# A change to a kernel

A Trainium2 kernel in raw Bass. Each change is traced through the code before it is run; then its result is given, and at the end why.

## The inputs

From the reference program:

~~~python
D_MODEL = 1024
BATCH = 1
SEQ = 1024
DEPTH = 1
DEC_BATCH = 8
DEC_SEQ = 1
PAST_LEN = 2048
PAGE_SIZE = 128
N_HEADS = 8
KV_HEADS = 2
HEADS_PER_GROUP = N_HEADS // KV_HEADS
HEAD_DIM = 64
Q_DIM = N_HEADS * HEAD_DIM
KV_DIM = KV_HEADS * HEAD_DIM
CMP_LEN = 32
CMP_STRIDE = 16
CMP_HID = 2 * HEAD_DIM
SEL_LEN = 64
N_SEL_BLOCKS = 16
WINDOW = 512
Q_BLOCK = 128
GM_GROUPS = 4
GM_CHUNK = 128
GM_DIM = D_MODEL // 2
GM_GROUP_DIM = GM_DIM // GM_GROUPS
D_FF = -(-8 * D_MODEL // (3 * 256)) * 256
PLE_DIM = 256
N_BUCKETS = 32
MAX_DISTANCE = 128
EPS = 1e-6
NEG_INF = -1e30
FORCE_SCORE = 1e6
IN_DIM = Q_DIM + 6 * KV_DIM + 3 * N_HEADS + 2 * GM_DIM + 2 * D_MODEL
kernel_name = 'nsa_gmlp_parallel_hybrid_step'
~~~

The reference program's inputs, by name, type and shape:

~~~text
x_prompt: float32 [1, 1024, 1024]
x_sample: float32 [8, 1, 1024]
cache_cmp_kv: float32 [1, 160, 128, 2, 2, 64]
cache_slc_kv: float32 [1, 160, 128, 2, 2, 64]
state_win_kv: float32 [1, 8, 512, 2, 2, 64]
page_table: int32 [8, 16]
p_prompt: float32 [1, 1, 1024, 256]
p_sample: float32 [1, 8, 1, 256]
rel_bias: float32 [32, 8]
ln_mix_pre: float32 [1, 1024]
w_in: float32 [1, 1024, 4376]
cmp_pe_k: float32 [1, 32, 64]
cmp_w1_k: float32 [1, 2048, 128]
cmp_w2_k: float32 [1, 128, 64]
cmp_pe_v: float32 [1, 32, 64]
cmp_w1_v: float32 [1, 2048, 128]
cmp_w2_v: float32 [1, 128, 64]
gm_ln_g: float32 [1, 512]
gm_ln_b: float32 [1, 512]
gm_ws: float32 [1, 4, 128, 128]
gm_bs: float32 [1, 4, 128]
w_branch_nsa: float32 [1, 512, 1024]
w_branch_gm: float32 [1, 512, 1024]
w_out: float32 [1, 1024, 1024]
ln_mix_post: float32 [1, 1024]
ln_ffn_pre: float32 [1, 1024]
w_ffn_gate: float32 [1, 1024, 2816]
w_ffn_up: float32 [1, 1024, 2816]
w_ffn_down: float32 [1, 2816, 1024]
ln_ffn_post: float32 [1, 1024]
w_ple: float32 [1, 256, 1024]
w_ple_gate: float32 [1, 1024, 1024]
ln_ple_post: float32 [1, 1024]
~~~

## The kernel

This version passes the check below. Parts that the changes do not touch are left out, as marked.

~~~python
import itertools
from contextlib import ExitStack
import concourse.bass as bass
from concourse import mybir
F32 = mybir.dt.float32
F32R = mybir.dt.float32r
I32 = mybir.dt.int32
ALU = mybir.AluOpType
ACT = mybir.ActivationFunctionType
AX = mybir.AxisListType.X
P = 128
D = 1024
T = 1024
B = 8
N = T + B
# ... lines 16 to 35 left out
OH_ALL = OH_SLC + 2048
def tokens(ap):
    return ap.rearrange("p (n w) -> p n w", n=NT)
def chunks(ap, n):
    return ap.rearrange("p (c t) -> p c t", c=n)
class Core:
    pass
class Stage:
    def __init__(self, k, name):
        self.k, self.name, self.stack, self.mine = k, name, ExitStack(), []
    def __enter__(self):
        self.stack.__enter__()
        return self
    def sems(self, names):
        new = [self.k.nc.alloc_semaphore(f"{self.name}_{n}") for n in names.split()]
        self.mine += new
        return new
    def psum(self, what, shape):
        return self.stack.enter_context(self.k.nc.psum_tensor(f"{self.name}_{what}", shape, F32))
    def block(self):
        return self.stack.enter_context(self.k.nc.Block())
    def __exit__(self, *a):
        self.stack.__exit__(*a)
        self.k.used += self.mine
def build(nc, g, out, scratch, kept):
    with ExitStack() as ctx:
        k = Core()
        k.nc, k.g, k.out, k.scratch, k.kept = nc, g, out, scratch, kept
        def sb(name, shape, dt=F32):
            return ctx.enter_context(nc.sbuf_tensor(name, shape, dt))
        base = -(-nc.sbuf_base // 32) * 32
        sizes = {"X": DC * N, "H": DC * N, "Z": 21360, "W": 2048, "CW": 4096, "E": 5632}
        sb("slab", [P, sum(sizes.values()) + 8])
        start, at = {}, base
        for n, words in sizes.items():
            start[n] = at
            at += 4 * words
        def place(name, region, shape, dt=F32, skip=0):
            return nc.alloc_sbuf_tensor_at(name, shape, dt, offset=start[region] + 4 * skip)
        k.X = place("X", "X", [P, DC, N])
        k.HL = place("HL", "X", [P, DC, N], F32R)
        k.Hr = place("Hr", "H", [P, DC * N])
        k.HH = place("HH", "H", [P, DC, N], F32R)
        k.Z = place("Z", "Z", [P, 21360])
        k.AH = place("AH", "Z", [P, FP, N], F32R)
        k.AL = place("AL", "Z", [P, FP, N], F32R, FP * N)
        k.XL = place("XL", "Z", [P, DC, N], F32R)
        k.W = place("W", "W", [P, 2, DC, P])
        k.CW = place("CW", "CW", [P, 4096])
        k.WS = place("WS", "CW", [P, 2, 2, DC, P], F32R)
        k.E = place("E", "E", [P, 5632])
        k.WB = place("WB", "E", [P, 2, 4, P], F32R, 4 * N)
        k.BH = place("BH", "Z", [P, 4, N], F32R, 8 * N)
        k.OGL = place("OGL", "Z", [P, 4, N], F32R, 13104)
        k.ONL = place("ONL", "Z", [P, 4, N], F32R, 17232)
        k.first_in = ctx.enter_context(nc.semaphore("first_in"))
        k.R1 = sb("R1", [P, N])
        k.ident = sb("ident", [P, P])
        k.ones = sb("ones", [P, P])
        k.gains = sb("gains", [P, 5, DC])
# ... lines 96 to 101 stand in the diff
        k.tiny = sb("tiny", [P, 16])
        k.tiny2 = sb("tiny2", [P, 8])
        k.KCS = sb("KCS", [P, 3, HD], F32R)
        k.KH = place("KH", "W", [P, 2, 2, T], F32R)
        k.KL = place("KL", "W", [P, 2, T], F32R, 4096)
        k.QT = place("QT", "H", [P, 2, 2, 2, P], F32R, 7168)
        k.QZ = sb("QZ", [P, 2, 2, 2, P], F32R)
        k.kvtok = k.Z[:, 0:9 * KV].rearrange("p (t f) -> p t f", f=KV)
        o = 9 * KV
        k.Q = chunks(k.Z[:, o:o + 4 * N], 4)
        k.KT3 = chunks(k.Z[:, o + 3 * N:o + 6 * N], 3)
        o += 4 * N
        k.KT = chunks(k.Z[:, o:o + 2 * N], 2)
        o += 2 * N
        k.OG = chunks(k.Z[:, o:o + 4 * N], 4)
        o += 4 * N
        k.ON = chunks(k.Z[:, o:o + 4 * N], 4)
        k.ONr = k.Z[:, o:o + 4 * N]
        k.XA = chunks(k.Z[:, o - 4 * N:o + 4 * N], 8)
        k.MT = chunks(k.Z[:, 0:8 * N], 8)
        k.MX = chunks(k.Z[:, 8 * N:16 * N], 8)
        k.F = chunks(k.Z[:, 2 * FP * N:(2 * FP + 8) * N], 8)
        k.sq = chunks(k.E[:, 2 * N:4 * N], 2)
        k.ssq = k.E[:, 4 * N:5 * N]
        k.wfull = [ctx.enter_context(nc.semaphore(f"weights_full_{i}")) for i in range(2)]
        k.wcount = [0, 0]
        k.vtok = k.E[:, 0:9 * GM].rearrange("p (t f) -> p t f", f=GM)
        k.KC = k.E[:, 0:9 * P].rearrange("p (b n) -> p b n", b=9)
        k.VC = k.E[:, 9 * P:18 * P].rearrange("p (b n) -> p b n", b=9)
        k.cmp_past = [k.ONr[:, 0:4096], k.Hr[:, 0:4096]]
        k.w1 = k.CW[:].rearrange("p (kv c m) -> p kv c m", kv=2, c=16)
        k.cmp_gathered = [ctx.enter_context(nc.semaphore(f"cmp_gathered_{i}")) for i in range(2)]
        k.w1_in = ctx.enter_context(nc.semaphore("w1_in"))
        k.kv_stored = ctx.enter_context(nc.semaphore("kv_stored"))
        xr = k.X[:].rearrange("p c t -> p (c t)")
        k.past = [x[:, 4096 * i:4096 * (i + 1)] for x in (xr, k.Hr) for i in range(2)]
        k.gathered = [ctx.enter_context(nc.semaphore(f"gathered_{i}")) for i in range(4)]
        k.NB = k.E[:, 2304:4352].rearrange("p (h j) -> p h j", h=H)
        k.BC = k.E[:, 4352:5304].rearrange("p (h m) -> p h m", h=H)
        k.WM = sb("WM", [P, P])
        k.att_in = ctx.enter_context(nc.semaphore("att_in"))
        k.rows_stored = ctx.enter_context(nc.semaphore("rows_stored"))
        k.prompt_in = ctx.enter_context(nc.semaphore("prompt_in"))
        k.used = []
        load_x(k)
        project(k)
        compress(k)
        forget_semaphores(k)
        sample_attention(k)
        prompt_attention(k)
        forget_semaphores(k)
        merge(k)
        out_projection(k)
        ffn(k)
        ple(k)
        store_y(k)
def load_x(k):
    nc, g = k.nc, k.g
    with Stage(k, "load") as st:
        xtok = k.Z[:, 0:9 * D].rearrange("p (t f) -> p t f", f=D)
        ps = st.psum("ps", [P, 3, 1024])
        tb = st.psum("tb", [P, 2, 512])
        x_in = st.sems(" ".join(f"x_in_{t}" for t in range(9)))
        gains_turned, gains_out, near_in, repeated, row_done, row_out, pid_done, eye_in, const_in, ones_set, transposed, copied_even, copied_odd, rel_in, rel_sub, pid_in, pid_mul, squared = st.sems(
# ... lines 166 to 275 left out
class SquareSum:
    def __init__(self, k, st):
        self.k = k
        self.go, self.squared, self.summed = st.sems("ssq_go ssq_squared ssq_summed")
# ... lines 280 to 292 left out
def norm_stage(k, name, src, residual=None, onto=None, spill=False, known=False):
    nc = k.nc
    with Stage(k, name) as st:
        ps = st.psum("ps", [P, NT, 512])
        squared, summed, mean, inverse, root, scaled, added_pool, added, spilled = st.sems(
# ... lines 298 to 306 left out
        def _(sp):
            if spill:
                sp.dma_start(k.kept, k.X[:].rearrange("p c t -> p (c t)")).then_inc(spilled, 16)
# ... lines 310 to 364 left out
class NormSplit:
    def __init__(self, k, st, gain, rstd):
        self.k, self.gain, self.rstd = k, gain, rstd
        self.scaled, self.hi_done, self.lo_done = st.sems("h_scaled h_hi h_lo")
# ... lines 369 to 388 left out
class GainSplit:
    def __init__(self, k, st, gain, src):
        self.k, self.gain, self.src = k, gain, src
        self.hi_done, self.lo_done = st.sems("h_hi h_lo")
# ... lines 393 to 412 left out
class RowRoot:
    def __init__(self, k, st, name):
        self.k = k
        self.rs = k.tiny[:, 0:9]
        self.cleared, self.mean, self.inverse, self.rooted = st.sems(" ".join(f"{name}_{x}" for x in ("cleared", "mean", "inverse", "rooted")))
    def clear(self, dve):
        self.k.nc.vector.memset(self.rs[:, TT:TT + 1], 1.0).then_inc(self.cleared, 1)
    def vector(self, dve, ps):
        nc = self.k.nc
        dve.wait_ge(self.cleared, 1)
# ... lines 423 to 451 left out
def project(k):
    nc, g, out, w = k.nc, k.g, k.out, k.g["w_in"]
    NG = 4
    with Stage(k, "proj") as st:
        acc = st.psum("acc", [P, 2, NT, 512])
        tp = st.psum("tp", [P, 2, 512])
        mm_done, acc_free, acted, tr_done, tp_free, hi_done, split_done, split_half, inverse, rooted, spilled, samples_copied = st.sems(
            "mm_done acc_free acted tr_done tp_free hi_done split_done split_half inverse rooted spilled samples_copied")
        gm_in, w_turned, w_masked, stats, norm, v_ready, biased, gated, smp_t, smp, v_stored = st.sems(
            "gm_in w_turned w_masked stats norm v_ready biased gated smp_t smp v_stored")
# ... lines 462 to 496 left out
        def _(sp):
            sp.dma_start(k.kept, k.Z[:, 13104:21360]).then_inc(spilled, 16)
# ... lines 499 to 684 left out
        def _(dve):
# ... lines 686 to 757 left out
            for u in range(at["q", 0], len(users)):
# ... lines 759 to 762 left out
                if users[u] == ("gm", 1):
                    dve.wait_ge(smp_t, 1)
                    for q in range(NG):
                        nc.vector.tensor_scalar(vs[:, q, :], tp[:, 1, q * B:(q + 1) * B], w00[:, q:q + 1], bs[:, q, 0:1],
                                                ALU.mult, ALU.add).then_inc(biased, 1)
                    dve.wait_ge(biased, NG)
# ... lines 769 to 782 left out
        to = k.E[:, 2048 * i:2048 * (i + 1)].rearrange("p (s r d) -> p s r d", s=2, r=16)
# ... lines 784 to 787 left out
def compress(k):
    nc, g = k.nc, k.g
    with Stage(k, "cmp") as st:
# ... lines 791 to 793 left out
        regrouped_k, regrouped_v, w2_in, w2_cleared, pe_copied, tr_done, tp_copied, pre_done, silu_done, kv_done, kv_copied, vc_cleared = st.sems(
# ... lines 795 to 944 left out
def sample_attention(k):
    nc, g = k.nc, k.g
    R = B * H
    with Stage(k, "smp") as st:
# ... lines 949 to 951 left out
        win_in = st.sems(" ".join(f"win_in_{j}" for j in range(4)))
        nb_in, cmp_set, bc_set, edge, keys_hi, keys_lo, keys_lo1, before_in, cleared, placed, qs_placed, q_ready, wide, gate_rows, gp_turned, group_out, scored_cmp, negated, exped_cmp, inverted_cmp, scaled, turned_cmp, turned_out, imp1, imp1_out, imp, imp_out, ranked, spread, mask_out, gates_done, gates_out, new_done, new_out = st.sems(
            "nb_in cmp_set bc_set edge keys_hi keys_lo keys_lo1 before_in cleared placed qs_placed q_ready wide gate_rows gp_turned group_out scored_cmp negated exped_cmp inverted_cmp scaled turned_cmp turned_out "
            "imp1 imp1_out imp imp_out ranked spread mask_out gates_done gates_out new_done new_out")
        win_done, turned, act_copied, dve_copied, self_done, scored, minimum, win_min, exped, selves, totals, pv_done, o_part, o_turned, o_done, zeroed = st.sems(
            "win_done turned act_copied dve_copied self_done scored minimum win_min exped selves totals pv_done o_part o_turned o_done zeroed")
# ... lines 958 to 973 left out
        on = [k.ONr[:, N * i:N * i + 1024] for i in range(4)]
# ... lines 975 to 988 left out
        before = on[1][0:R, 592:856]
# ... lines 990 to 1007 left out
        copied = {"act": act_copied, "dve": dve_copied}
# ... lines 1009 to 1013 left out
        def _(sp):
# ... lines 1015 to 1017 left out
            for b in range(B):
                if b == 4:
                    sp.wait_ge(pv_done, 1)
# ... lines 1021 to 1028 left out
        def _(pool):
            gather_past(k, pool, 3)
            for b in range(4, B):
                pool.wait_ge(pv_done, 1)
# ... lines 1033 to 1038 left out
            pool.wait_ge(pv_done, 2)
# ... lines 1040 to 1051 left out
        def _(pe):
# ... lines 1053 to 1098 left out
            def values(i, x):
# ... lines 1100 to 1108 left out
                if x == 3:
                    last.then_inc(pv_done, 1)
# ... lines 1111 to 1126 left out
            pe.wait_ge(q_ready, 2)
# ... lines 1128 to 1185 left out
        def _(act):
            def copy(dst, src):
                return nc.scalar.activation(dst, src, ACT.Copy)
            def keys_here(i, some):
                for q, j in some:
                    if copier[("keys", i, q, j)][0] == "act":
                        copy_keys(act, copy, act_copied, i, q, j)
            act.wait_ge(cleared, 2)
            for i in range(2):
                own = slice(i * HD, (i + 1) * HD)
                nc.scalar.activation(QM[own, :, 4 * i:4 * i + 4], k.Q[own, :, T:N].rearrange("p c b -> p b c"), ACT.Copy,
                                     scale=-1.0).then_inc(q_ready, 1)
# ... lines 1198 to 1232 left out
        def _(dve):
# ... lines 1234 to 1240 left out
            nc.vector.memset(padded, 0.0).then_inc(cleared, 1)
            nc.vector.memset(GP4, 0.0).then_inc(cleared, 1)
            dve.wait_ge(k.sel_in, 7 * 16)
            dve.wait_ge(cleared, 2)
# ... lines 1245 to 1259 left out
            dve.wait_ge(cleared, 2)
# ... lines 1261 to 1293 left out
            def keys_here(i, some):
                for q, j in some:
                    if copier[("keys", i, q, j)][0] == "dve":
                        copy_keys(dve, nc.vector.tensor_copy, dve_copied, i, q, j)
# ... lines 1298 to 1317 left out
            for i in range(2):
                keys_here(i, units[i][0:8])
                dve.wait_ge(self_done, i + 1)
                if i:
                    dve.wait_ge(selves, 2)
                nc.vector.tensor_copy(selfs, misc[:, 384:386]).then_inc(minimum, 1)
                for q in range(5):
                    if q < 3:
                        keys_here(i, units[i][8 + 4 * q:12 + 4 * q])
                    if q < 4:
                        selected_minimum(i, q)
                dve.wait_ge(scored, 5 * i + 5)
                nc.vector.tensor_reduce(nm[:, 1:2], sc[:, 4, :], AX, ALU.min).then_inc(win_min, 1)
                dve.wait_ge(win_min, 2 * i + 1)
                nc.vector.tensor_tensor(nm[:, 1:2], nm[:, 1:2], selfs[:, 1:2], ALU.min).then_inc(win_min, 1)
                for x in (4, 0, 1, 2, 3):
                    u = ("p", i, x, 0)
                    dve.wait_ge(turned, uses.index(u) + 1)
                    nc.vector.tensor_copy(PT[:, 4 * x:4 * x + 4], tp[:, uses.index(u) % 2, :]
                                          .rearrange("p (c j h) -> p c j h", c=4, j=4)[:, :, :, 0:H]).then_inc(dve_copied, 1)
                dve.wait_ge(exped, 3 * i + 3)
                dve.wait_ge(selves, 2 * i + 2)
                nc.vector.tensor_reduce(total, lay.rearrange("p (r x) -> p r x", r=2), AX, ALU.add).then_inc(totals, 1)
                dve.wait_ge(totals, 3 * i + 1)
                nc.vector.reciprocal(F, total).then_inc(totals, 1)
                dve.wait_ge(totals, 3 * i + 2)
                nc.vector.tensor_tensor(F, F, gates[:, i, 1:3], ALU.mult).then_inc(totals, 1)
                dve.wait_ge(totals, 3 * i + 3)
                if i:
                    dve.wait_ge(keys_hi, 3)
                    nc.vector.tensor_tensor(k.KL[g1_], k.KT[g1_, :, 0:T], k.KH[g1_, 1].bitcast(F32), ALU.subtract).then_inc(keys_lo1, 1)
                dve.wait_ge(new_out, 1)
                dve.wait_ge(pv_done, i + 1)
                a, b_ = VR[:, i, 0, :], VR[:, i, 1, :]
                nc.vector.scalar_tensor_tensor(out=a, in0=a, scalar=lay[:, 2:3], in1=misc[:, 0:P], op0=ALU.mult, op1=ALU.add).then_inc(o_part, 1)
                nc.vector.scalar_tensor_tensor(out=b_, in0=b_, scalar=lay[:, 5:6], in1=misc[:, P:2 * P], op0=ALU.mult, op1=ALU.add).then_inc(o_part, 1)
                nc.vector.tensor_scalar(OH, misc[:, 2 * P:3 * P], gates[:, i, 0:1], None, ALU.mult).then_inc(o_part, 1)
                dve.wait_ge(o_part, 5 * i + 3)
                nc.vector.scalar_tensor_tensor(out=OH, in0=a, scalar=F[:, 0:1], in1=OH, op0=ALU.mult, op1=ALU.add).then_inc(o_part, 1)
                dve.wait_ge(o_part, 5 * i + 4)
                nc.vector.scalar_tensor_tensor(out=OH, in0=b_, scalar=F[:, 1:2], in1=OH, op0=ALU.mult, op1=ALU.add).then_inc(o_part, 1)
                dve.wait_ge(o_turned, i + 1)
                for gr in range(2):
                    h0 = slice(gr * HD, (gr + 1) * HD)
                    nc.vector.tensor_copy(k.ON[h0, :, T + 4 * i:T + 4 * i + 4],
                                          misc[h0, 0:P].rearrange("p (j x) -> p x j", j=4)[:, 4 * gr:4 * gr + 4, :]).then_inc(o_done, 1)
                if i == 0:
                    attention_constants()
            dve.wait_ge(keys_lo1, 1)
            dve.wait_ge(cmp_set, 7)
            dve.wait_ge(edge, 2)
            dve.wait_ge(o_done, 4)
            dve.wait_ge(gates_out, 2)
            dve.wait_ge(group_out, 1)
def prompt_attention(k):
    nc = k.nc
    S = 8 * TT
    with Stage(k, "att") as st:
        sS = st.psum("slc", [P, 1024])
        sW = st.psum("win", [P, 1024])
        tp = st.psum("tp", [P, 3, 512])
        op = st.psum("op", [P, 512])
        q_hi, q_ready, scored_s, scored_w, biased, neg_s, neg_w, exp_s, exp_w, factor_s, factor_w, p_ready, pt_done, act_copied, dve_copied, pv_done, o_copied, cleared, x_back = st.sems(
            "q_hi q_ready scored_s scored_w biased neg_s neg_w exp_s exp_w factor_s factor_w p_ready pt_done act_copied dve_copied pv_done o_copied cleared x_back")
        xr = k.X[:].rearrange("p c t -> p (c t)")
        PR = [k.Hr[:, 0:1792], k.Hr[:, 1792:3584], xr[:, 5920:7712]]
        flat = [xr[:, 4128:5920], k.Hr[:, 3584:5376], k.Hr[:, 5376:7168]]
        QT = k.QT
        small = k.tiny
        nm = [small[:, 0:3], small[:, 3:6]]
        l = [small[:, 6:9], small[:, 9:12], small[:, 12:15]]
        li = [k.tiny2[:, 0:3], k.tiny2[:, 3:6]]
        lo = [k.tiny2[:, 6:7], k.tiny2[:, 7:8]]
        plan, ng, g0, copier = [], [], [], []
        counts = {"act": 0, "dve": 0}
        for small in range(TT // 2):
            for c, t, gr in itertools.product(range(4), (small, TT - 1 - small), range(2)):
                    wb = list(range(max(0, t - 4), t + 1))
                    plan.append((t, c, gr, wb))
                    g0.append(len(copier))
                    ng.append(-(-(t + 1 + len(wb) + 1) // 4))
                    for q in range(ng[-1]):
                        who = "dve" if q == ng[-1] - 1 else "act"
                        counts[who] += 1
                        copier.append((who, counts[who]))
        copied = {"act": act_copied, "dve": dve_copied}
        S0 = [512 * gr if t < 4 else 0 for t, c, gr, wb in plan]
        W0 = [512 * gr if t < 3 else 0 for t, c, gr, wb in plan]
        CMP = [W0[s] + (448 if plan[s][0] < 3 else 640) for s in range(S)]
        def blocks(s):
            t, c, gr, wb = plan[s]
            return [P * j for j in range(t + 1)] + [1024 + P * j for j in range(len(wb))] + [1664]
        def turned(s, j):
            if s % 4 < 3:
                return flat[s % 4][:, j * P:(j + 1) * P]
            return k.kvtok[:, j % 8, (j // 8) * P:(j // 8 + 1) * P]
        def turned_group(s, q, m):
            if s % 4 < 3:
                return flat[s % 4][:, 512 * q:512 * q + m * P].rearrange("p (j n) -> p j n", n=P)
            return k.kvtok[:, 4 * (q % 2):4 * (q % 2) + m, P * (q // 2):P * (q // 2 + 1)]
        def evacuate(s, q):
            m = min(4, len(blocks(s)) - 4 * q)
            bank = (g0[s] + q) % 3
            return turned_group(s, q, m), tp[:, bank, 0:m * P].rearrange("p (j n) -> p j n", n=P)
        block = st.block()
        @block.sync
        def _(sp):
            sp.dma_start(xr[:, 0:4 * N], k.kept[:, 0:4 * N]).then_inc(x_back, 16)
            sp.dma_start(k.kvtok[:, 0:8, 256:384], weight(k.g["w_in"], GB0)).then_inc(k.first_in, 16)
            sp.dma_start(k.kvtok[:, 0:4, 512:640], weight(k.g["w_branch_gm"], 0)).then_inc(k.first_in, 16)
            sp.wait_ge(k.first_in, 32)
# ... lines 1429 to 1436 stand in the diff
                _, c, gr, _ = plan[s]
                return k.QT[:, (s // 4) % 2, (s // 2) % 2, gr, :], k.QZ[:, (s // 4) % 2, (s // 2) % 2, gr, :]
            def selected_scores(s):
                t, c, gr, wb = plan[s]
                q, q_own = queries(s)
                if s % 4 == 0:
                    pe.wait_ge(q_ready, 4 * (s // 4) + 4)
                free = s - 1 if S0[s] else s
                if free > 0:
                    pe.wait_ge(exp_s, free)
                w = (t + 1) * P
                for a in range(0, w, 512):
                    e = min(w, a + 512)
                    o = sS[:, S0[s] + a:S0[s] + e]
                    nc.tensor.matmul(o, q, k.KH[:, gr, 0, a:e], start=True, stop=False)
                    last = nc.tensor.matmul(o, q_own, k.KL[:, 0, a:e], start=False, stop=True)
                last.then_inc(scored_s, 1)
            def window_scores(s):
                t, c, gr, wb = plan[s]
                q, q_own = queries(s)
                free = s - 1 if W0[s] else s
                if free > 0:
                    pe.wait_ge(exp_w, free)
                w, k0 = len(wb) * P, wb[0] * P
                for a in range(0, w, 512):
                    e = min(w, a + 512)
                    o = sW[:, W0[s] + a:W0[s] + e]
                    nc.tensor.matmul(o, q, k.KH[:, gr, 1, k0 + a:k0 + e], start=True, stop=False)
                    nc.tensor.matmul(o, q_own, k.KL[:, 1, k0 + a:k0 + e], start=False, stop=True)
                o = sW[:, CMP[s]:CMP[s] + HD]
                nc.tensor.matmul(o, q, k.KCS[:, gr, :], start=True, stop=False)
                nc.tensor.matmul(o, q_own, k.KCS[:, 2, :], start=False, stop=True).then_inc(scored_w, 1)
            def turns(s):
                t, c, gr, wb = plan[s]
                cols = blocks(s)
                for q in range(ng[s]):
                    g = g0[s] + q
                    need = 1 + (4 * q + 3 > t) + (4 * q + 3 > t + len(wb))
                    pe.wait_ge(p_ready, 3 * s + need)
                    if g >= 3:
                        who, n = copier[g - 3]
                        pe.wait_ge(copied[who], n)
                    for j, a in enumerate(cols[4 * q:4 * q + 4]):
                        last = nc.tensor.transpose(tp[:, g % 3, j * P:(j + 1) * P], PR[s % 3][:, a:a + P], k.ident[:])
                    last.then_inc(pt_done, 1)
            def products(p, half):
                t, c, _, wb = plan[2 * p]
                keys = [(b, 384) for b in range(t + 1)] + [(b, 640) for b in wb]
                n = len(keys) + 1
                span = range(0, n // 2) if half == 0 else range(n // 2, n)
                for q in range(span[0] // 4, span[-1] // 4 + 1):
                    who, m = copier[g0[2 * p + 1] + q]
                    pe.wait_ge(copied[who], m)
                if half == 0 and p:
                    pe.wait_ge(o_copied, p)
                for j, gr in [(j, gr) for j in span for gr in range(2)]:
                    o = op[gr * HD:(gr + 1) * HD, 0:P]
                    if j < n - 1:
                        b, f = keys[j]
                        last = nc.tensor.matmul(o, k.kvtok[:, b, f + gr * HD:f + (gr + 1) * HD], turned(2 * p + gr, j),
                                                start=(j == 0), stop=False)
                    else:
                        last = nc.tensor.matmul(o, k.VC[:, 8, gr * HD:(gr + 1) * HD], turned(2 * p + gr, j),
                                                start=False, stop=True)
                if half == 1:
                    last.then_inc(pv_done, 1)
            pe.wait_ge(cleared, 4)
            for s in range(S + 4):
                if s < S:
                    selected_scores(s)
                if 2 <= s < S + 2:
# ... lines 1508 to 1515 stand in the diff
                t, c, gr, wb = plan[s]
                if s >= 3:
                    act.wait_ge(pt_done, g0[s - 2])
                pr, b, w = PR[s % 3], s % 2, (t + 1) * P
                act.wait_ge(neg_s, s + 1)
                nc.scalar.activation(pr[:, 0:w], sS[:, S0[s]:S0[s] + w], ACT.Exp, bias=nm[b][:, 0:1], scale=-1.0,
                                     accum_out=l[s % 3][:, 0:1]).then_inc(exp_s, 1)
            def window_exps(s):
                t, c, gr, wb = plan[s]
                pr, b, w = PR[s % 3], s % 2, len(wb) * P
                act.wait_ge(neg_w, 2 * s + 2)
                nc.scalar.activation(pr[:, 1024:1024 + w], sW[:, W0[s]:W0[s] + w], ACT.Exp, bias=nm[b][:, 1:2], scale=-1.0,
                                     accum_out=l[s % 3][:, 1:2])
                nc.scalar.activation(pr[:, 1664:1664 + NCP], sW[:, CMP[s]:CMP[s] + NCP], ACT.Exp, bias=nm[b][:, 2:3], scale=-1.0,
                                     accum_out=l[s % 3][:, 2:3]).then_inc(exp_w, 1)
            def copies(s):
                for q in range(ng[s]):
                    if copier[g0[s] + q][0] == "act":
                        act.wait_ge(pt_done, g0[s] + q + 1)
                        if s >= 4:
                            act.wait_ge(pv_done, s // 2 - 1)
                        dst, src = evacuate(s, q)
                        nc.scalar.activation(dst, src, ACT.Copy).then_inc(act_copied, 1)
            def output(p):
                t, c, _, _ = plan[2 * p]
                act.wait_ge(pv_done, p + 1)
                nc.scalar.activation(k.ON[:, c, t * P:(t + 1) * P], op[:, 0:P], ACT.Copy).then_inc(o_copied, 1)
            act.wait_ge(cleared, 3)
            for s in range(S + 5):
                if s % 2 == 0 and s >= 6:
                    output((s - 6) // 2)
                if 2 <= s < S + 2:
                    copies(s - 2)
                if s < S:
                    selected_exps(s)
                    window_exps(s)
        @block.gpsimd
        def _(pool):
            for s in range(S):
                t, c, gr, wb = plan[s]
                h = c + 4 * gr
                for j, (a, w, ready) in enumerate(((0, (t + 1) * P, factor_s), (1024, len(wb) * P, factor_w), (1664, NCP, factor_w))):
                    r = (j + 1) % 3
                    x = PR[s % 3][:, a:a + w]
                    pool.wait_ge(ready, s + 1)
                    nc.gpsimd.tensor_scalar(x, x, li[s % 2][:, j:j + 1], k.gtok[:, t, 3 * h + r:3 * h + r + 1], ALU.mult, ALU.mult).then_inc(p_ready, 1)
        @block.vector
        def _(dve):
            def queries(i):
                t, c = plan[4 * i][0:2]
                q = k.Q[:, c, 0:T].rearrange("p (t n) -> p t n", n=P)[:, t:TT - t:TT - 1 - 2 * t, :]
                if i >= 2:
                    dve.wait_ge(scored_w, 4 * (i - 1))
                for gr in range(2):
                    own = slice(gr * HD, (gr + 1) * HD)
                    nc.vector.tensor_scalar(QT[own, i % 2, :, gr, :], q[own], -1.0, None, ALU.mult).then_inc(q_hi, 1)
                for gr in range(2):
                    own, other = slice(gr * HD, (gr + 1) * HD), slice((1 - gr) * HD, (2 - gr) * HD)
                    dve.wait_ge(q_hi, 2 * i + gr + 1)
                    nc.vector.scalar_tensor_tensor(out=QT[other, i % 2, :, gr, :], in0=q[own], scalar=-1.0,
                                                   in1=QT[own, i % 2, :, gr, :].bitcast(F32), op0=ALU.mult,
                                                   op1=ALU.subtract).then_inc(q_ready, 1)
                    nc.vector.tensor_copy(k.QZ[own, i % 2, :, gr, :], QT[own, i % 2, :, gr, :].bitcast(F32)).then_inc(q_ready, 1)
            done = [0]
            def selected_minima(s):
# ... lines 1581 to 1584 left out
                dve.wait_ge(scored_s, s + 1)
                w, top = (t + 1) * P, 3.0e38
                if w > near:
                    nc.vector.tensor_reduce(nm[b][:, 0:1], sS[:, S0[s]:S0[s] + w - near], AX, ALU.min).then_inc(biased, 1)
                    done[0] += 1
                    dve.wait_ge(biased, done[0])
                    top = nm[b][:, 0:1]
                x = sS[:, S0[s] + w - near:S0[s] + w]
                nc.vector.tensor_tensor_reduce(out=x, in0=x, in1=nb, scale=1.0, scalar=top, op0=ALU.add, op1=ALU.min,
                                               accum_out=nm[b][:, 0:1]).then_inc(neg_s, 1)
            def window_minima(s):
# ... lines 1596 to 1600 left out
                dve.wait_ge(scored_w, s + 1)
                w, top, far = len(wb) * P, 3.0e38, 0
                if len(wb) == 5:
                    x, far = sW[:, 0:P], P
                    nc.vector.tensor_tensor_reduce(out=x, in0=x, in1=k.WM[:], scale=1.0, scalar=top, op0=ALU.add, op1=ALU.min,
                                                   accum_out=nm[b][:, 1:2]).then_inc(biased, 1)
                    done[0] += 1
                if w - near > far:
                    nc.vector.tensor_reduce(lo[b], sW[:, w0 + far:w0 + w - near], AX, ALU.min).then_inc(biased, 1)
# ... lines 1610 to 1612 left out
                nc.vector.tensor_tensor_reduce(out=x, in0=x, in1=k.BC[:, h, a:a + NCP], scale=1.0, scalar=3.0e38, op0=ALU.add,
                                               op1=ALU.min, accum_out=nm[b][:, 2:3]).then_inc(neg_w, 1)
                if w - near > far:
                    dve.wait_ge(biased, done[0])
                    top = lo[b]
                    if far:
                        nc.vector.tensor_tensor(lo[b], lo[b], nm[b][:, 1:2], ALU.min).then_inc(biased, 1)
                        done[0] += 1
                        dve.wait_ge(biased, done[0])
                x = sW[:, w0 + w - near:w0 + w]
                nc.vector.tensor_tensor_reduce(out=x, in0=x, in1=nb, scale=1.0, scalar=top, op0=ALU.add, op1=ALU.min,
                                               accum_out=nm[b][:, 1:2]).then_inc(neg_w, 1)
            def selected_inverse(s):
                dve.wait_ge(exp_s, s + 1)
                if s >= 2:
                    dve.wait_ge(p_ready, 3 * s - 5)
                nc.vector.reciprocal(li[s % 2][:, 0:1], l[s % 3][:, 0:1]).then_inc(factor_s, 1)
            def window_inverses(s):
                dve.wait_ge(exp_w, s + 1)
                if s >= 2:
                    dve.wait_ge(p_ready, 3 * s - 3)
                nc.vector.reciprocal(li[s % 2][:, 1:3], l[s % 3][:, 1:3]).then_inc(factor_w, 1)
            def copies(s):
                for q in range(ng[s]):
                    if copier[g0[s] + q][0] == "dve":
                        dve.wait_ge(pt_done, g0[s] + q + 1)
                        if s >= 4:
                            dve.wait_ge(pv_done, s // 2 - 1)
                        dst, src = evacuate(s, q)
                        nc.vector.tensor_copy(dst, src).then_inc(dve_copied, 1)
            for b in range(3):
                nc.vector.memset(PR[b][:, 1664:1792], 0.0).then_inc(cleared, 1)
            nc.vector.memset(k.QZ[:].bitcast(F32), 0.0).then_inc(cleared, 1)
            dve.wait_ge(cleared, 4)
# ... lines 1647 to 1660 left out
def merge(k):
    nc, g, w = k.nc, k.g, k.g["w_in"]
    with Stage(k, "merge") as st:
        acc = st.psum("acc", [P, 2, NT, 512])
        gates_done, branch_done, scaled, sig, gated, merged, hi_done, split_half, split_done, bw_hi, bw_done, b_hi, b_lo = st.sems(
# ... lines 1666 to 1687 left out
                    sp.wait_ge(bw_done, u)
                if j == 0:
                    for gr in range(2):
                        sp.dma_start(k.W[gr * HD:(gr + 1) * HD, 1, 0:4, :], nsa[gr][:, :, m * P:(m + 1) * P]).then_inc(k.wfull[1], 16)
                else:
                    sp.dma_start(k.W[:, 1, 0:4, :], weight(g["w_branch_gm"], m * P)).then_inc(k.wfull[1], 16)
            sp.wait_ge(split_done, 16)
            sp.dma_start(k.W[:, 0, 0:8, :], weight(g["w_out"], 0)).then_inc(k.wfull[0], 16)
        @block.tensor
        def _(pe):
            for u, (j, m) in enumerate(tiles):
                if u == 0:
                    pe.wait_ge(split_half, 1)
                    split_tile(k, acc, 0, 0, k.HH, k.HL, 4, more=True, wait=(pe, h.lo_done))
                    pe.wait_ge(split_done, 1)
                    split_tile(k, acc, 0, 0, k.HH, k.HL, DC, first=4, wait=(pe, h.lo_done)).then_inc(gates_done, 1)
                else:
                    pe.wait_ge(split_done, u + 1)
                    pe.wait_ge(scaled, u)
                    split_tile(k, acc, 0, u % 2, k.HH, k.HL, DC).then_inc(gates_done, 1)
                pe.wait_ge(bw_done, u + 1)
                if u:
                    pe.wait_ge(gated, u)
                for c in range(4):
                    if m == 0:
                        pe.wait_ge(b_lo, 4 * (1 - j) + c + 1)
                    for part, src in ((0, k.BH), (0, low[j]), (1, k.BH)):
                        for n in range(NT):
                            last = nc.tensor.matmul(acc[:, 1, n, 0:NW], k.WB[:, part, c, :], src[:, c, n * NW:(n + 1) * NW],
                                                    start=(c == 0 and part == 0 and src is k.BH), stop=(c == 3 and part == 1))
                last.then_inc(branch_done, 1)
        @block.gpsimd
        def _(pool):
            pool.wait_ge(k.first_in, 32)
            for b in range(2):
                c = slice(4 * b, 4 * b + 4)
                nc.gpsimd.tensor_copy(k.WS[:, 0, 0, c, :], first_gate[:, c, :]).then_inc(hi_done, 1)
                pool.wait_ge(hi_done, b + 1)
                nc.gpsimd.tensor_tensor(k.WS[:, 0, 1, c, :], first_gate[:, c, :], k.WS[:, 0, 0, c, :].bitcast(F32),
                                        ALU.subtract).then_inc(split_half if b == 0 else split_done, 1)
            branch = [0]
            for u, (j, m) in enumerate(tiles):
                if u:
                    pool.wait_ge(k.wfull[0], base[0] + 16 * u)
                    if u >= 2:
                        pool.wait_ge(gates_done, u - 1)
                    split_weights(k, pool, 0, u % 2, DC, hi_done, u + 1, split_done)
                    branch[0] += 32 if j == 0 else 16
                    pool.wait_ge(k.wfull[1], base[1] + branch[0])
                    pool.wait_ge(branch_done, u)
                wb = k.W[:, 1, 0:4, :] if u else first_branch
                nc.gpsimd.tensor_copy(k.WB[:, 0], wb).then_inc(bw_hi, 1)
                pool.wait_ge(bw_hi, u + 1)
                nc.gpsimd.tensor_tensor(k.WB[:, 1], wb, k.WB[:, 0].bitcast(F32), ALU.subtract).then_inc(bw_done, 1)
            pool.wait_ge(k.wfull[0], base[0] + 16 * 16)
            pool.wait_ge(gates_done, 15)
            split_weights(k, pool, 0, 0, DC, hi_done, 17, split_done)
        @block.scalar
        def _(act):
            def high(j):
# ... lines 1748 to 1753 stand in the diff
                if u == 8:
                    act.wait_ge(branch_done, 8)
                    high(0)
                act.wait_ge(scaled, u + 1)
                nc.scalar.activation(SA[:, u % 2, :], SA[:, u % 2, :], ACT.Sigmoid).then_inc(sig, 1)
        @block.vector
        def _(dve):
            def lows(j):
                for c in range(4):
# ... lines 1763 to 1768 stand in the diff
                dve.wait_ge(gates_done, u + 1)
                if u >= 2:
                    dve.wait_ge(gated, u - 1)
                nc.vector.tensor_tensor(tokens(SA[:, u % 2, :]), acc[:, 0, :, 0:NW], tokens(k.R1[:]), ALU.mult).then_inc(scaled, 1)
                if u == 8:
                    lows(0)
                dve.wait_ge(sig, u + 1)
                dve.wait_ge(branch_done, u + 1)
                if j == 1:
                    nc.vector.tensor_tensor(tokens(k.MT[:, m, :]), tokens(SA[:, u % 2, :]), acc[:, 1, :, 0:NW], ALU.mult).then_inc(gated, 1)
                else:
                    if m >= 2:
                        dve.wait_ge(merged, m - 1)
                    nc.vector.tensor_tensor(tokens(TM[:, u % 2, :]), tokens(SA[:, u % 2, :]), acc[:, 1, :, 0:NW], ALU.mult).then_inc(gated, 1)
                    dve.wait_ge(gated, u + 1)
                    nc.vector.tensor_tensor(k.MT[:, m, :], k.MT[:, m, :], TM[:, u % 2, :], ALU.add).then_inc(merged, 1)
            dve.wait_ge(merged, 8)
def one(ap, m):
    return tokens(ap[:, bass.ds(m, 1), :].rearrange("p a t -> p (a t)"))
def out_projection(k):
    nc, g = k.nc, k.g
    with Stage(k, "out") as st:
        acc = st.psum("acc", [P, 2, NT, 512])
        mm_done, acc_free, hi_done, split_done, m_hi, m_lo, x_back = st.sems(
            "mm_done acc_free hi_done split_done m_hi m_lo x_back")
        squares = SquareSum(k, st)
        base = list(k.wcount)
        k.wcount[0] += 3 * 16
        k.wcount[1] += 4 * 16
        block = st.block()
        @block.sync
        def _(sp):
            for m in range(1, 8):
                if m >= 3:
                    sp.wait_ge(split_done, m - 2)
                sp.dma_start(k.W[:, m % 2, :, :], weight(g["w_out"], m * P)).then_inc(k.wfull[m % 2], 16)
            sp.wait_ge(m_lo, DC)
            sp.dma_start(k.Z[:, 0:DC * N], k.kept).then_inc(x_back, 16)
            sp.wait_ge(x_back, 16)
        @block.gpsimd
        def _(pool):
            for m in range(1, 8):
                pool.wait_ge(k.wfull[m % 2], base[m % 2] + 16 * ((m + 1) // 2 if m % 2 else m // 2))
                if m >= 2:
                    pool.wait_ge(mm_done, m - 1)
                split_weights(k, pool, m % 2, m % 2, DC, hi_done, m - 1, split_done)
        @block.tensor
        def _(pe):
            for m in range(8):
                if m:
                    pe.wait_ge(split_done, m)
                if m >= 2:
                    pe.wait_ge(acc_free, m - 1)
                split_tile(k, acc, m % 2, m % 2, k.HH, k.HL, DC, wait=(pe, m_lo) if m == 0 else None).then_inc(mm_done, 1)
        @block.scalar
        def _(act):
            for c in range(DC):
                nc.scalar.activation(k.HH[:, c, :], k.MT[:, c, :], ACT.Copy).then_inc(m_hi, 1)
            for m in range(8):
                act.wait_ge(mm_done, m + 1)
# ... lines 1829 to 1840 left out
def ffn(k):
    nc, g = k.nc, k.g
    with Stage(k, "ffn") as st:
        acc = st.psum("acc", [P, 2, NT, 512])
        aux = st.psum("aux", [P, 2, 512])
        gate_done, up_done, silu_done, gated, down_done, acc_free, hi_done, split_done, slot_ok, a_hi, a_lo, x_back, scaled, rescaled, spread, mixed, x_new, squared2, summed2, r_copied, spilled, zeroed = st.sems(
            "gate_done up_done silu_done gated down_done acc_free hi_done split_done slot_ok a_hi a_lo x_back scaled rescaled spread mixed x_new squared2 summed2 r_copied spilled zeroed")
# ... lines 1848 to 1865 left out
        def _(sp):
# ... lines 1867 to 1877 left out
            sp.dma_start(k.X[:].rearrange("p c t -> p (c t)"), k.kept).then_inc(x_back, 16)
            sp.wait_ge(x_back, 16)
# ... lines 1880 to 1956 left out
        def _(act):
# ... lines 1958 to 1966 left out
            act.dma_start(k.kept, k.Z[:, 0:DC * N]).then_inc(spilled, 16)
# ... lines 1968 to 2036 left out
def ple(k):
    nc, g = k.nc, k.g
    with Stage(k, "ple") as st:
        acc = st.psum("acc", [P, 2, NT, 512])
        tp = st.psum("tp", [P, 2, 512])
        p_in, tr_done, tr_copied, gate_done, e_done, sig, gated, hi_done, split_done, slot_ok, spread, mixed, x_new, x_hi, x_lo, scaled = st.sems(
# ... lines 2043 to 2141 left out
def store_y(k):
    nc = k.nc
    with Stage(k, "store") as st:
        ps = st.psum("ps", [P, 2, 2, 1024])
        turned, scaled, summed, stores = st.sems("turned scaled summed stores")
# ... lines 2147 to 2246 left out
def kernel(**inputs):
# ... lines 2248 to 2261 left out
    kept = nc.dram_tensor("kept_x", (128, 8 * 1032), _mybir.dt.float32, kind="Internal").ap()
    build(nc, g, out, scratch, kept)
    r = _run(nc, [arrays], core_ids=[0])
    return tuple(_np.asarray(r.results[0][f"out_{n}"]).reshape(full) for n, _, full in _OUTS)
~~~

## The check

Each version is built for the chip and then run in the instruction-level simulator with its race detector on. The run must end, and the outputs must be finite and agree with the reference within bounds. A version can fail by a data race, a semaphore race, a deadlock, NaN or inf, wrong values, a read of memory that it has not written, or a refusal by the build. The simulator fills memory that was never written with NaN and refuses most reads of bytes that still belong to an earlier tile.

## Change 1, to the kernel above

~~~diff
--- before.py
+++ after.py
@@ -96,6 +96,7 @@
         k.gtok = sb("gtok", [P, TT, 24])
         k.gfm = sb("gfm", [24, B])
         k.sel = sb("sel", [P, 496])
+        k.x_last = ctx.enter_context(nc.semaphore("x_last"))
         k.sel_in = ctx.enter_context(nc.semaphore("sel_in"))
         k.pid = sb("pid", [P, B], I32)
         k.relb = sb("relb", [33, H])
@@ -1429,8 +1430,8 @@
             sp.wait_ge(pv_done, S // 2 - 1)
             sp.dma_start(xr[:, 4 * N:5 * N], k.kept[:, 4 * N:5 * N]).then_inc(x_back, 16)
             sp.wait_ge(pt_done, g0[S - 1])
-            sp.dma_start(xr[:, 5 * N:8 * N], k.kept[:, 5 * N:8 * N]).then_inc(x_back, 16)
-            sp.wait_ge(x_back, 48)
+            sp.dma_start(xr[:, 5 * N:8 * N], k.kept[:, 5 * N:8 * N]).then_inc(k.x_last, 16)
+            sp.wait_ge(x_back, 32)
         @block.tensor
         def _(pe):
             def queries(s):
@@ -1508,8 +1509,9 @@
                     turns(s - 2)
                 if s < S:
                     window_scores(s)
-                if s >= 4:
-                    products(s // 2 - 2, s % 2)
+                if s >= 4 and s % 2 == 0:
+                    products(s // 2 - 2, 0)
+                    products(s // 2 - 2, 1)
         @block.scalar
         def _(act):
             def selected_exps(s):
@@ -1748,6 +1750,8 @@
                 for c in range(4):
                     nc.scalar.activation(k.BH[:, c, :], raw[j][:, c, :], ACT.Copy).then_inc(b_hi, 1)
             for c in range(DC):
+                if c == 5:
+                    act.wait_ge(k.x_last, 16)
                 h.scalar(act, c)
             high(1)
             for u, (j, m) in enumerate(tiles):
@@ -1763,6 +1767,8 @@
                     dve.wait_ge(b_hi, 4 * (1 - j) + c + 1)
                     nc.vector.tensor_tensor(low[j][:, c, :], raw[j][:, c, :], k.BH[:, c, :].bitcast(F32), ALU.subtract).then_inc(b_lo, 1)
             for c in range(DC):
+                if c == 5:
+                    dve.wait_ge(k.x_last, 16)
                 h.vector(dve, c)
             lows(1)
             for u, (j, m) in enumerate(tiles):
~~~

### Trace

1. The hunks, in order.
- Hunk 1 adds `k.x_last`, a semaphore entered in the outer `ctx`, not in a `Stage`.
- Hunk 2 (sync, prompt attention) makes the last reload `xr[:, 5N:8N]` increment `k.x_last`, and lowers the final wait on `x_back` from 48 to 32.
- Hunk 3 (tensor) issues both halves of `products(p, ...)` at even s. This touches PSUM `op`, `pv_done`, `copied[...]` and `o_copied`.
- Hunk 4 (scalar, merge) waits for `k.x_last` ≥ 16 before `h.scalar(act, 5)`.
- Hunk 5 (vector, merge) does the same before `h.vector(dve, 5)`.

2. Can the new semaphore be lost between stages? `prompt_attention(k)` is followed by `forget_semaphores(k)`, whose body is left out. `Stage.__exit__` adds only `self.mine` to `k.used`, and `k.x_last` never enters `mine`. It stands where `k.first_in` and `k.wfull` stand. `k.first_in` gets 32 in this stage and is waited for at 32 by merge's pool, so a count of that kind lives across the forget. `k.x_last` has one increment of 16 in the whole program and starts at 0. The Trainium skill's overview gives 256 semaphores per core; the total here cannot be formed from the printed lines. Growth is one.

3. `x_back` in prompt attention. The increments are now 16 for `xr[:, 0:4N]` and 16 for `4N:5N`, 32 in all. `sp.wait_ge(x_back, 32)` is the full sum, so neither transfer can be partly landed when it passes. Nothing in flight still increments `x_back` when the stage's semaphores are forgotten.

4. What bytes does the in-flight transfer write? N = 1032, so 5N:8N is words 5160 to 8256. `flat[0]` is 4128:5920 and `PR[2]` is 5920:7712. S = 8·8 = 64.
- `flat[0]` serves s%4 == 0, last s = 60, read by `products(30, ...)`. The wait `pv_done >= S//2 - 1 = 31` needs p = 30 finished.
- `PR[2]` serves s%3 == 2, last s = 62, read by `turns(62)`. The wait `pt_done >= g0[63]` covers every group of s ≤ 62. Its writers, Exp and the pool's multiply for s = 62, precede those transposes through `p_ready`.
- s = 63 uses `PR[0]` and `kvtok`, and s = 62 turns into `flat[2]`, in `Hr`. Neither lies in the range.
The start conditions hold.

5. Hunk 3 makes `pv_done` rise earlier. Did anybody lean on its old lateness? Formerly the p-th increment came at iteration 2p+5, after `turns(2p+3)`; now at 2p+4, after `turns(2p+2)`. The first reload, behind `pv_done` 31, would formerly follow `turns(63)`. Now it follows `turns(62)`. It writes only 4128:5160, inside `flat[0]`, which the transposes do not read. Both copiers wait `pv_done >= s//2 - 1`. For s = 4 that is 1, so p = 0 is finished, the reader of s = 0 and 1. `flat[s % 4]` is therefore free. For s = 63 the wait is 30, so p = 29 (s = 58, 59) is done and the `kvtok` slot is free. The increment still hangs on the last matmul of half 1, and matmuls complete in program order by the skill's TensorE page.

6. Does half 1 at an even iteration wait on something that the tensor engine must first issue? At s = 4, p = 0: t = 0, n = 3, one group. Half 0 is span 0:1, half 1 is 1:3, both need group 0 of s = 1. `turns(1)` ran at iteration 3.
At s = 6, p = 1: t = 7, wb has 5 entries, n = 14, four groups. Half 1 is span 7:14, groups 1 to 3 of s = 3. `turns(3)` ran at iteration 5.
The scalar engine copies s = 3 at its iteration 5, behind `selected_exps(4)` and `window_exps(4)`, whose scores were issued at tensor iteration 4. The pv wait for s = 3 is skipped.
At p = 30, iteration 64: copies(61) stand at scalar iteration 63 and wait `pv_done >= 29`, met at tensor iteration 60.

7. Group 3 of s = 3 belongs to the vector engine, and its main loop (1647 to 1660) is left out. Could its copies come only after scores from iteration 2p+5? The passing code answers through another line: at even p with t = 0 (`small` = 0), half 0 already needs the vector engine's single group of s = 2p+1 at iteration 2p+4. Where the next unit has at least three groups, as t = 7 has four, `turns(2p+2)` also waits `copied` for `g - 3`, which takes in every group of 2p+1. For p = 1 the next unit s = 4 has one group, so this second argument does not cover it; the first rests on the loop treating every s alike. The scores of 2p+4 are issued before the products in either order, so a vector loop that works on s = 2p+4 first is also served.

8. `op` and its accumulation. Half 0 waits `o_copied >= p`, the scalar engine's output(p−1) at its iteration 2p+4. That output waits `pv_done >= p`, issued at tensor iteration 2p+2. No cycle: before it the scalar engine needs scores up to 2p+3 and pt groups of 2p+1, all issued. Half 1 follows with no new start flag; `start=(j == 0)` falls only in half 0. The two `gr` outputs lie in partitions 0:64 and 64:128, different quadrants, so neither start clears the other's bits. No reader touches `op` between halves.

9. The tail. The loop is `range(S + 4)`, s to 67. Products run at 64 (p = 30) and 66 (p = 31). Formerly p = 31 took 66 and 67. Iteration 67 now does nothing. `turns(63)` ran at 65. 32 pairs give `pv_done` 32, and scalar `output(31)` at s = 68 finds it.

10. Merge: who reads X words from 5N on before the wait? `h.scalar(act, c)` and `h.vector(dve, c)` are split by chunk c of N words, and chunk 5 starts at 5160, the transfer's first word. Both engines wait on the full 16, which the DMA page calls the only value meaning all landed. GainSplit's body is left out, so whether a call looks one chunk ahead is not visible. The tensor engine reads `HL`, which shares X's bytes, through `wait=(pe, h.lo_done)`. Pool's printed lines touch `WS`, `WB`, `W` and the first tiles only.

11. Could `HL[:, c]` for c < 5 be written over the landing data? Those are words 0:5160, reloaded under `x_back`. Chunks 5 to 7 are written only after the wait. The DRAM side: `k.kept` is next written in ffn by a scalar-engine DMA, and that engine has passed the `x_last` wait in merge.

12. Deadlock in merge: the transfer's waits on `pv_done` and `pt_done` were passed by sync before it was issued, so it depends on nothing in merge. `b_hi`, `b_lo` and `lo_done` are only later.

13. Weighing. No fault has followed from the printed lines. The riskiest new access is the split of X chunks 5 to 7 in merge while the reload may still fly; `act.wait_ge(k.x_last, 16)` and `dve.wait_ge(k.x_last, 16)` close it, subject to GainSplit working chunk by chunk. Second is the earlier half 1 against the unseen vector loop, closed by the t = 0 case. The forecast is that the version passes.

Verdict before the run: it passes the check (chance of passing: 86 in 100).

### Result

The version passed the check. It also gave the right result on a Trainium2 chip.

## Why change 1 passed

A near version failed with a semaphore race:

~~~text
SemaphoreRace: Activation (I-11511) waits for semaphore $101 x_back >= 32, which can be met by SP (I-4601) (incremented it to 32) and also by SP (I-4603) (incremented it to 48): on hardware the wait may pass after either.
~~~

From that version to this one:

~~~diff
--- before.py
+++ after.py
@@ -97,5 +97,5 @@
         k.gfm = sb("gfm", [24, B])
         k.sel = sb("sel", [P, 496])
-        k.x_back = ctx.enter_context(nc.semaphore("x_back"))
+        k.x_last = ctx.enter_context(nc.semaphore("x_last"))
         k.sel_in = ctx.enter_context(nc.semaphore("sel_in"))
         k.pid = sb("pid", [P, B], I32)
@@ -1379,6 +1379,6 @@
         tp = st.psum("tp", [P, 3, 512])
         op = st.psum("op", [P, 512])
-        q_hi, q_ready, scored_s, scored_w, biased, neg_s, neg_w, exp_s, exp_w, factor_s, factor_w, p_ready, pt_done, act_copied, dve_copied, pv_done, o_copied, cleared = st.sems(
-            "q_hi q_ready scored_s scored_w biased neg_s neg_w exp_s exp_w factor_s factor_w p_ready pt_done act_copied dve_copied pv_done o_copied cleared")
+        q_hi, q_ready, scored_s, scored_w, biased, neg_s, neg_w, exp_s, exp_w, factor_s, factor_w, p_ready, pt_done, act_copied, dve_copied, pv_done, o_copied, cleared, x_back = st.sems(
+            "q_hi q_ready scored_s scored_w biased neg_s neg_w exp_s exp_w factor_s factor_w p_ready pt_done act_copied dve_copied pv_done o_copied cleared x_back")
         xr = k.X[:].rearrange("p c t -> p (c t)")
         PR = [k.Hr[:, 0:1792], k.Hr[:, 1792:3584], xr[:, 5920:7712]]
@@ -1424,13 +1424,13 @@
         @block.sync
         def _(sp):
-            sp.dma_start(xr[:, 0:4 * N], k.kept[:, 0:4 * N]).then_inc(k.x_back, 16)
+            sp.dma_start(xr[:, 0:4 * N], k.kept[:, 0:4 * N]).then_inc(x_back, 16)
             sp.dma_start(k.kvtok[:, 0:8, 256:384], weight(k.g["w_in"], GB0)).then_inc(k.first_in, 16)
             sp.dma_start(k.kvtok[:, 0:4, 512:640], weight(k.g["w_branch_gm"], 0)).then_inc(k.first_in, 16)
             sp.wait_ge(k.first_in, 32)
             sp.wait_ge(pv_done, S // 2 - 1)
-            sp.dma_start(xr[:, 4 * N:5 * N], k.kept[:, 4 * N:5 * N]).then_inc(k.x_back, 16)
+            sp.dma_start(xr[:, 4 * N:5 * N], k.kept[:, 4 * N:5 * N]).then_inc(x_back, 16)
             sp.wait_ge(pt_done, g0[S - 1])
-            sp.dma_start(xr[:, 5 * N:8 * N], k.kept[:, 5 * N:8 * N]).then_inc(k.x_back, 16)
-            sp.wait_ge(k.x_back, 16)
+            sp.dma_start(xr[:, 5 * N:8 * N], k.kept[:, 5 * N:8 * N]).then_inc(k.x_last, 16)
+            sp.wait_ge(x_back, 32)
         @block.tensor
         def _(pe):
@@ -1751,6 +1751,6 @@
                     nc.scalar.activation(k.BH[:, c, :], raw[j][:, c, :], ACT.Copy).then_inc(b_hi, 1)
             for c in range(DC):
-                if c >= 4:
-                    act.wait_ge(k.x_back, 32 if c == 4 else 48)
+                if c == 5:
+                    act.wait_ge(k.x_last, 16)
                 h.scalar(act, c)
             high(1)
@@ -1768,6 +1768,6 @@
                     nc.vector.tensor_tensor(low[j][:, c, :], raw[j][:, c, :], k.BH[:, c, :].bitcast(F32), ALU.subtract).then_inc(b_lo, 1)
             for c in range(DC):
-                if c >= 4:
-                    dve.wait_ge(k.x_back, 32 if c == 4 else 48)
+                if c == 5:
+                    dve.wait_ge(k.x_last, 16)
                 h.vector(dve, c)
             lows(1)
~~~

The change lets the reload of `xr[:, 5 * N:8 * N]` fly past the end of prompt attention. The easiest break is merge reading chunk 5, whose first word is 5 · 1032 = 5160, before it lands.

The increment `.then_inc(k.x_last, 16)` and the waits `act.wait_ge(k.x_last, 16)` and `dve.wait_ge(k.x_last, 16)` at `c == 5` prevent that. No other printed increment reaches `k.x_last`, so 16 has one meaning. Sync's `sp.wait_ge(x_back, 32)` is the full sum of the other two reloads, so chunks 0 to 4 are in before the block ends.

The near version put all three reloads on `k.x_back`, ended sync on 16 and let merge wait for 32 at `c == 4`. The message names that wait: I-4601 takes the count to 32 and I-4603 to 48, and either can meet it. These are likely the second and third reloads. The rule comes from the message. The Trainium skill's DMA page gives the chip's side: completions of two DMAs in flight on one semaphore can mix, so a partial count proves neither landed. The near version on a chip: not run.

The merged `products` halves are safe too: `turns(2p+1)` is issued before iteration 2p+4, and `o_copied` still guards `op`.

The trace in hindsight. Steps 3 and 10 decided it: full count on `x_back`, own semaphore for the late reload.

Step 5 is false in "The first reload, behind `pv_done` 31": that is the second reload, 4N:5N; the first, 0:4N, has no such wait. Its conclusion stands, since the words 4128:5160 and the iterations 2p+4 and 2p+5 recount correctly.

Steps 2, 7 and 10 leaned on left-out lines: the body of `forget_semaphores` and the semaphore total, the vector engine's main loop, and the body of GainSplit. The pass settles these for the check: the semaphore survives and fits, half 1 at the even iteration does not deadlock, and no chunk is read ahead of its wait. The chip run gave the right result as well.

To carry over. When a DMA's wait is moved into a later stage, check that every increment which a wait on its semaphore does not count is ordered after that wait or after the increments that the wait counts; where it is ordered after neither, give the late transfer a semaphore of its own or make the wait the full sum.
